# A change to a kernel

A Trainium2 kernel in raw Bass. Each change is traced through the code before it is run; then its result is given, and at the end why.

## The inputs

From the reference program:

~~~python
D_MODEL = 2048
BATCH = 1
SEQ = 256
DEPTH = 2
HEAD_DIM = 64
A_Q_HEADS = D_MODEL // (2 * HEAD_DIM)
A_KV_HEADS = 2
A_WINDOW = 128
B_HEADS = D_MODEL // (2 * HEAD_DIM)
C_HEADS = D_MODEL // HEAD_DIM
C_PAIRS = ((128, 1), (512, 4), (2048, 16))
BLOCK = 128
D_FF = ((8 * D_MODEL // 3 + 255) // 256) * 256
N_EVEN = (DEPTH + 1) // 2
N_ODD = DEPTH // 2
EVEN_IN = (A_Q_HEADS + 2 * A_KV_HEADS + 3 * B_HEADS) * HEAD_DIM
EVEN_OUT = (A_Q_HEADS + B_HEADS) * HEAD_DIM
ODD_IN = 3 * C_HEADS * HEAD_DIM
ODD_OUT = C_HEADS * HEAD_DIM
RMS_EPS = 1e-6
kernel_name = 'hybrid_swa_sink_stickbreak_dilated'
_drawn_inputs = setup_inputs
def setup_inputs(seed: int = 0) -> dict:
    key = jax.random.key(seed)
    ks = jax.random.split(key, 15)
    def normal(k, shape, scale):
        return jax.random.normal(k, shape, jnp.float32) * scale
    out_scale = (2.0 * DEPTH) ** -0.5
    return {
        'x': normal(ks[0], (BATCH, SEQ, D_MODEL), 1.0),
        'attn_norm': 1.0 + normal(ks[1], (DEPTH, D_MODEL), 0.1),
        'ffn_norm': 1.0 + normal(ks[2], (DEPTH, D_MODEL), 0.1),
        'even_w_in': normal(ks[3], (N_EVEN, D_MODEL, EVEN_IN), D_MODEL ** -0.5),
        'even_q_norm': 1.0 + normal(ks[4], (N_EVEN, HEAD_DIM), 0.1),
        'even_k_norm': 1.0 + normal(ks[5], (N_EVEN, HEAD_DIM), 0.1),
        'even_sinks': normal(ks[6], (N_EVEN, A_Q_HEADS), 0.5),
        'even_w_out': normal(ks[7], (N_EVEN, EVEN_OUT, D_MODEL), EVEN_OUT ** -0.5 * out_scale),
        'odd_w_in': normal(ks[8], (N_ODD, D_MODEL, ODD_IN), D_MODEL ** -0.5),
        'odd_q_norm': 1.0 + normal(ks[9], (N_ODD, HEAD_DIM), 0.1),
        'odd_k_norm': 1.0 + normal(ks[10], (N_ODD, HEAD_DIM), 0.1),
        'odd_w_out': normal(ks[11], (N_ODD, ODD_OUT, D_MODEL), ODD_OUT ** -0.5 * out_scale),
        'ffn_w_gate': normal(ks[12], (DEPTH, D_MODEL, D_FF), D_MODEL ** -0.5),
        'ffn_w_up': normal(ks[13], (DEPTH, D_MODEL, D_FF), D_MODEL ** -0.5),
        'ffn_w_down': normal(ks[14], (DEPTH, D_FF, D_MODEL), D_FF ** -0.5 * out_scale),
    }
def setup_inputs(seed=0):
    import zlib
    import numpy as np
    out = dict(_drawn_inputs(seed))
    spreads = {}
    factors = {'even_q_norm': 6.21,
     'even_k_norm': 5.646,
     'even_sinks': 23.683,
     'odd_q_norm': 4.162,
     'odd_k_norm': 4.096}
    for name, (base, spread) in spreads.items():
        noise = np.random.default_rng([zlib.crc32(name.encode()), seed]).standard_normal(out[name].shape)
        drawn = base * np.exp(spread * noise) if base else spread * noise
        out[name] = __import__('jax').numpy.asarray(drawn.astype(out[name].dtype))
    for name, factor in factors.items():
        out[name] = (out[name] * factor).astype(out[name].dtype)
    return out
~~~

## The kernel

This version passes the check below. Parts that the changes do not touch are left out, as marked.

~~~python
from contextlib import ExitStack, contextmanager
import numpy as np
import concourse.bass as bass
from concourse import mybir
F32 = mybir.dt.float32
F32R = mybir.dt.float32r
U16 = mybir.dt.uint16
ALU = mybir.AluOpType
ACT = mybir.ActivationFunctionType
AX_X = mybir.AxisListType.X
P = 128
HD = 64
GROUP = 8
NB = 512
CHUNK = 4 * NB
HALF = CHUNK // 2
RAW = 4
SPLIT = 4
AHEAD = 3
EPS = 1e-6
NEG = -1e30
S384 = 3 * P
PAIRS = GROUP // 2
VISITS_A = ((4, (), (0, 1)), (12, (0,), (2, 3)), (20, (1, 2), (4, 5)), (28, (3, 4), (6, 7)), (36, (5, 6), ()), (38, (7,), ()))
CHAINS_A = ((4, 9), (8, 13), (12, 17), (16, 21), (20, 25), (24, 29), (28, 33), (31, 36))
VISITS_B = ((40, 44, 47, 51, 54, 58, 62, 66, 70, 73, 76), (0, 1, 2, 3, None, 4, 5, 6, 7), 2)
TURN_A = (7, 9, 11, 13, 15, 17, 19, 20)
class Count:
    def __init__(self):
        self.c, self.per, self.i = 0, 0, None
    def past(self, n):
        return self.i is not None or self.c >= n
    def value(self, more=0, unit=1):
        at = (self.c + more) * unit
        return at if self.i is None else self.i * (self.per * unit) + at
    def slot(self, ring, more=0):
        assert self.per % ring == 0
        return (self.c + more) % ring
    def turn(self, ring, more=0, plus=0, unit=1):
        at = ((self.c + more) // ring + plus) * unit
        return at if self.i is None else self.i * (self.per // ring * unit) + at
# ... lines 42 to 46 left out
        self.xT = Count()
# ... lines 48 to 51 left out
        self.pair = Count()
        self.hT = Count()
        self.kt = Count()
        self.sets = [Count(), Count()]
    @contextmanager
    def loop(self, eng, rounds, sets=(0, 0), **per):
        known = {"half": self.half, "chunk": self.chunk, "norm": self.norm, "qkT": self.qkT, "pair": self.pair,
                 "hT": self.hT, "kt": self.kt}
        every = [(v, per.get(k, 0)) for k, v in known.items()] + list(zip(self.sets, sets))
        start = [v.c for v, _ in every]
        with eng.Fori(0, rounds) as i:
            for v, k in every:
                v.i, v.per = (i, k) if k else (None, 0)
            yield i
            for (v, k), c in zip(every, start):
                assert v.c == c + k, (v.c, c, k)
                v.i, v.c, v.per = None, c + rounds * k, 0
# ... lines 69 to 81 left out
def visit_steps(pv, qk, scored):
    gone = min(pv, default=0)
    return ([("pv", j, gone, scored) for j in pv] + [("qk", j, gone, scored) for j in qk]
            + [(what, j, gone, scored) for j in pv for what in ("hi", "lo")])
def chain_steps(j, t, at, merge):
    return [(what, j, 0, 0) for what, k in (("score", at), ("scale", at + 1), ("words", at + 2),
                                            ("merge low", merge), ("merge high", merge + 1)) if k == t]
def steps_a(t):
    out, scored = [], 0
    for v, pv, qk in VISITS_A:
        scored += len(qk)
        if v == t:
            out += visit_steps(pv, qk, scored)
    for j, (at, merge) in enumerate(CHAINS_A):
        out += chain_steps(j, t, at, merge)
    return out
# ... lines 98 to 132 left out
def decoder_kernel(nc, widths, x_in, attn_norm, ffn_norm, even_w_in, even_q_norm, even_k_norm, even_sinks,
                   even_w_out, odd_w_in, odd_q_norm, odd_k_norm, odd_w_out, w_gate, w_up, w_down,
                   consts, bias_in, out):
    _, SEQ, D = x_in.shape
    FF = w_gate.shape[2]
    MT = SEQ // P
    KT = D // P
    JB = D // NB
    FB = FF // NB
    FK = FF // P
    NA = even_sinks.shape[1]
    NC = D // HD
    CG = NC // GROUP
    assert MT == 2 and KT == 16 and JB == 4 and NA == 2 * GROUP and FF % NB == 0
    AQ, AK = NA * HD, 2 * HD
    OFF, at = {}, 0
# ... lines 149 to 151 left out
    BIG = ("b_keep", "b_mask", "tri", "ones")
    CONSTS = len(widths) - 1 - len(BIG) + 8 + 1
    HALVES = 4 + 8 * 8 + 2 * 4 * 8 + 3 * CG * 8 + 2 * (2 * FB * 8 + FK * 2)
    BQ = AQ + 2 * AK
    with ExitStack() as ctx:
        def sb(name, shape, dt, stack=ctx):
            return stack.enter_context(nc.sbuf_tensor(name, shape, dt))
        def sem(name):
            return ctx.enter_context(nc.semaphore(name))
# ... lines 161 to 163 left out
        w_lo = sb("w_lo", [P, SPLIT, HALF], F32R)
        xT_hi = sb("xT_hi", [P, KT, SEQ], F32R)
        xT_lo = sb("xT_lo", [P, KT, SEQ], F32R)
        x = sb("x", [P, MT, D], F32)
        with ExitStack() as s1:
            stage_hi = sb("stage_hi", [P, 4, SEQ], F32R, s1)
            stage_lo = sb("stage_lo", [P, 4, SEQ], F32R, s1)
            hT = sb("hT", [P, FK, SEQ], F32, s1)
            silu_g = sb("silu_g", [P, MT, NB], F32, s1)
            hid = sb("hid", [P, MT, NB], F32, s1)
            words = sb("words", [P, 2, MT, NB], U16, s1)
            wordsT = sb("wordsT", [P, 2, 4, SEQ], U16, s1)
        oT_hi = sb("oT_hi", [P, KT, SEQ], F32R)
        oT_lo = sb("oT_lo", [P, KT, SEQ], F32R)
        q_nat = sb("q_nat", [P, MT, NB], F32)
        k_nat = sb("k_nat", [P, MT, NB], F32)
        v_nat = sb("v_nat", [P, MT, NB], F32)
        qT = sb("qT", [P, 4, SEQ], F32)
        kT = sb("kT", [P, 4, SEQ], F32)
        sq = sb("sq", [P, MT, NB], F32)
        n_words = sq[:, :, :].rearrange("p m n -> p (m n)").bitcast(U16).rearrange("p (w m n) -> p w m n", w=2, m=MT)
# ... lines 185 to 197 left out
        ident = c["ident"]
        gains = sb("gains", [P, 2 * 2 * KT], F32)
        qk_gain = sb("qk_gain", [P, 4], F32)
        sinks = sb("sinks", [P, NA], F32)
        sumsq = sb("sumsq", [P, MT, JB], F32)
        msq = sb("msq", [P, MT], F32)
        rstd = sb("rstd", [P, MT], F32)
        hsum = sb("hsum", [P, MT * GROUP], F32)
        hrstd = sb("hrstd", [P, MT * GROUP], F32)
        smax = sb("smax", [P, 2, 2], F32)
        nmax = sb("nmax", [P, 2, 2], F32)
        den = sb("den", [P, 2, 2], F32)
        sink_e = sb("sink_e", [P, 2, 2], F32)
        rden = sb("rden", [P, 2, 2], F32)
        acc = [ctx.enter_context(nc.psum_tensor(f"acc{i}", [P, NB], F32)) for i in range(4)]
        work_all = ctx.enter_context(nc.psum_tensor("work", [P, 4, NB], F32))
        work = [work_all[:, i, :] for i in range(4)]
        down_bank = [work[0:2], acc[0:2], work[2:4], acc[2:4]]
        raw_loaded = [sem(f"raw_loaded{i}") for i in range(RAW)]
        first_loaded = sem("first_loaded")
        third_loaded = sem("third_loaded")
        zeros_made = sem("zeros_made")
        const_loaded = sem("const_loaded")
        big_loaded = sem("big_loaded")
        x_loaded = [sem(f"x_loaded{j}") for j in range(JB)]
        gain_loaded = sem("gain_loaded")
        bias_loaded = [sem(f"bias_loaded{i}") for i in range(2)]
        hi_ready = sem("hi_ready")
        lo_ready = sem("lo_ready")
        half_used = sem("half_used")
        acc_free = [sem(f"acc_free{i}") for i in range(2)]
        gainT_done = sem("gainT_done")
        gains_ready = sem("gains_ready")
        x_ready = sem("x_ready")
        xT_done = sem("xT_done")
        xhi_ready = sem("xhi_ready")
        xT_ready = sem("xT_ready")
        first_hi = sem("first_hi")
        first_lo = sem("first_lo")
        sumsq_ready = sem("sumsq_ready")
        msq_ready = sem("msq_ready")
        rstd_ready = sem("rstd_ready")
        hsum_ready = sem("hsum_ready")
        hrstd_ready = sem("hrstd_ready")
        normed = sem("normed")
        qkT_done = sem("qkT_done")
        qkT_ready = sem("qkT_ready")
        s_done = sem("s_done")
        s_ready = sem("s_ready")
        p_made = sem("p_made")
        mid_done = sem("mid_done")
        pt_ready = sem("pt_ready")
        pt_merged = sem("pt_merged")
        log_ready = sem("log_ready")
        mid_ready = sem("mid_ready")
        tri_made = sem("tri_made")
        thi_ready = sem("thi_ready")
        tlo_ready = sem("tlo_ready")
        o_done = sem("o_done")
        ohi_ready = sem("ohi_ready")
        oT_ready = sem("oT_ready")
        words_ready = sem("words_ready")
        p_split = sem("p_split")
        n_split = sem("n_split")
        n_turned = sem("n_turned")
        n_merged = sem("n_merged")
        n_ready = sem("n_ready")
        p_turned = [sem(f"p_turned{i}") for i in range(2)]
        wordsT_loaded = sem("wordsT_loaded")
        hT_ready = sem("hT_ready")
        shi_ready = sem("shi_ready")
# ... lines 269 to 281 left out
        stored = sem("stored")
        def xT_banks(j, pair):
            return (work[0:2], work[2:4], acc[0:2])[j % 2 if pair is None else pair]
        def heads_view(t):
            return t.rearrange("p m (h d) -> p (m h) d", d=HD)
        k_dup = k_nat[:, 0, :].rearrange("p (m n) -> p m n", m=MT)
        def score_banks(j):
            b0 = 2 * (j % 2)
            return work_all[:, b0:b0 + 2, 0:S384]
        def out_banks(j):
            b0 = 2 * (j % 2)
            return work_all[:, b0:b0 + 2, S384:NB]
        def cut(t):
            return t.rearrange("p h (b k) -> p h b k", k=P)[:, :, 0:3:2, :]
        def for_cut(t):
            return t[:, :].unsqueeze(1).unsqueeze(1).broadcast_to([P, 2, 2, P])
        def load_x(eng, j):
            eng.dma_start(x[:, :, j * NB:(j + 1) * NB],
                          x_in[0].rearrange("(m p) n -> p m n", p=P)[:, :, j * NB:(j + 1) * NB]
                          ).then_inc(x_loaded[j], 16)
        def taken_out(eng, n):
            for free, taken in zip(acc_free, n.sets):
                if taken.past(1):
                    eng.wait_ge(free, taken.value())
        TURNS_B = ((19, (29, 32), 35, q_nat, qT, NA // 2), (32, (38, 39), None, k_nat, kT, NA // 2),
                   (41, (53, 54), 55, q_nat, qT, NA // 2 + PAIRS), (49, (56, 57), None, k_nat, kT, NA // 2 + PAIRS))
        def walk(eng, e):
# ... lines 309 to 311 left out
            def half(**what):
                e.half(**what)
                n.half.c += 1
            def evacuate(dst, acc_set, pairs=0):
                e.evacuate(dst, acc_set, pairs)
                n.sets[acc_set].c += 1
            def xT(gain, j, needs=None, pair=None):
                e.xT(gain, j, needs, pair)
                n.xT.c += 1
            def norm_b(t):
                e.norm_b(t)
                n.norm.c += 1
            def qkT(src, dst, gain, gone=0):
                e.qkT(src, dst, gain, gone)
                n.qkT.c += 1
            def attend(slots, k, kind, kt0, layer_c=None, kv=None):
                steps = steps_a(k) if kind == "soft" else [step + (0,) for step in steps_at(slots, k)]
                for what, j, gone, scored in steps:
                    e.attend(what, j, gone, kind, kt0, layer_c, kv, scored)
                if k == slots[0][-1] + 1:
                    n.pair.c += sum(v is not None for v in slots[1])
            def nat_words(src, plain=False):
                e.nat_words(src, plain)
                n.turn.c += 1
# ... lines 336 to 356 left out
            def needed(x0, k):
                return (first_lo, 1) if x0 + k == 0 else (xT_ready, x0 + k // 2 + 1)
            def block(acc_set, src=(xT_hi, xT_lo), extra=None, first=False, added=None):
                x0 = n.xT.c // JB * JB if n.xT.c % JB else n.xT.c - JB
                for k in range(8):
                    half(src=src, kts=(2 * k, 2 * k + 1), acc_set=acc_set, start=k == 0, stop=k == 7,
                         needs=needed(x0, k) if first else None, added=added)
                    if extra:
                        extra(k)
            def residual(banks):
                e.residual(banks)
                n.x.c += 1
            def down_residual(j, behind=0):
                e.down_residual(j, behind)
                n.x.c += 1
            def rms(step):
                if 0 <= step < JB:
                    e.squares(step)
                if step == JB:
                    e.rms()
                    n.rms.c += 1
            def stick(t):
                attend(VISITS_B, t, "stick", NA // 2)
                for i, (words, merges, scale, src, dst, scored) in enumerate(TURNS_B):
                    if t in merges:
                        (e.nat_merge if dst is qT else e.key_merge)(dst, merges.index(t), i + 2, scored)
                    if t == scale:
                        e.nat_scale(HD ** -0.5, i + 2)
                    if t == words:
                        nat_words(src, True)
            def out_projection(gain, kind):
                src = (oT_hi, oT_lo)
                p0 = n.pair.c // (KT) * KT
# ... lines 390 to 414 left out
            def feed_forward(layer):
                x0 = n.x.c
                def with_gate(k):
                    if k == 1:
                        xT(2 + layer, 3, x0)
                    rms(k - 2)
# ... lines 421 to 426 left out
                def hidden(j, k):
                    if k == 1:
                        e.hidden_words()
                    if k == 3:
                        e.hidden_turn()
                    if k == 7:
                        e.hidden(j)
                        n.hT.c += 1
                def ff_block(j, extra=None):
                    block(0, extra=lambda k: hidden(j, k))
                    e.gate(0)
                    n.sets[0].c += 1
                    block(1, extra=extra)
                    e.up(1)
                    n.sets[1].c += 1
                def stage(kt, slot):
                    e.stage(kt, slot)
                    n.kt.c += 1
# ... lines 445 to 447 left out
                def rows(at, tiles=4, start=False):
                    for t in range(tiles):
                        half(down=0, stage=t, start=start and t == 0)
                        if start:
                            hidden(FB - 1, 2 * t)
                        stage(at + t + 1, (t + 1) % 4)
                        half(down=1, stage=t, start=start and t == 0)
                        if start:
                            hidden(FB - 1, 2 * t + 1)
# ... lines 457 to 484 left out
            def with_a_queries(k):
                if k in (1, 3):
                    xT(0, 2 + k // 2)
                rms(k - 3)
# ... lines 489 to 537 left out
            def with_queries(k):
                if k == 0:
                    down_residual(3, 1)
                if k == 1:
                    xT(1, 2, x0, pair=1)
                if k == 3:
                    xT(1, 3, x0 + 1, pair=0)
                rms(k - 2)
# ... lines 546 to 559 left out
        def nothing(*args, **named):
            return None
# ... lines 562 to 580 left out
        def _(sp):
            n = Counts()
            def chunk(src, tiles=None):
                if n.chunk.past(RAW):
                    sp.wait_ge(lo_ready, n.chunk.value(1 - RAW, unit=2))
                s = n.chunk.slot(RAW)
                dst = raw[:, s, :]
                if tiles:
                    dst = dst.rearrange("p (t n) -> p t n", t=tiles)
                sp.dma_start(dst, src).then_inc(raw_loaded[s], 16)
                n.chunk.c += 1
            def columns(w, cols, which=range(KT // 4), after=None):
                wv = w.rearrange("(c t p) n -> c p t n", t=4, p=P)
                for k in which:
                    chunk(wv[k][:, :, cols], 4)
                    if after and k in after:
                        after[k]()
            turned, turned_nat = Count(), Count()
            def turn_nat():
                turned_nat.c += 1
                sp.wait_ge(n_split, turned_nat.c)
                if turned_nat.c > 1:
                    sp.wait_ge(n_merged, 2 * (turned_nat.c - 1))
                sp.dma_start_transpose(n_wordsT[:, :, :, :, :].rearrange("p w m t q -> p (w m t) q"),
                                       n_words.rearrange("p w m n -> p (w m n)")).then_inc(n_turned, 16)
            def turn_weights():
                turned.c += 1
                b = (turned.c - 1) % 2
                sp.wait_ge(p_split, turned.c)
                if turned.c > 2:
                    sp.wait_ge(pt_merged, 2 * (turned.c - 2))
                sp.dma_start_transpose(p_wordsT[:, b, :, :, :].rearrange("p w h (k q) -> p (w h k) q", q=P),
                                       p_words[:, b, :, :, :].rearrange("p w h k -> p (w h k)")
                                       ).then_inc(p_turned[b], 16)
                if turned.c + 2 <= bias_in.shape[0]:
                    load_bias(turned.c + 1)
            def load_bias(s):
                if s >= 2:
                    sp.wait_ge(max_made, s - 1)
                sp.dma_start(bias[:, s % 2, :, :], bias_in[s]).then_inc(bias_loaded[s % 2], 16)
            def after(turns, chunks):
                return {k: turns[c] for k, c in chunks if c in turns}
            def out_projection(w, turns={}):
                for which in (range(3), [3]):
                    for j in range(JB):
                        first = 3 * j if len(which) == 3 else 12 + j
                        columns(w, slice(j * NB, (j + 1) * NB), which,
                                after(turns, [(k, first + i) for i, k in enumerate(which)]))
            def feed_forward(layer):
                with n.loop(sp, FB, chunk=8) as j:
                    columns(w_gate[layer], bass.ds(j * NB, NB))
                    columns(w_up[layer], bass.ds(j * NB, NB))
                with n.loop(sp, FK // 4 - 1, chunk=4) as j:
                    for t in range(4):
                        chunk(w_down[layer][bass.ds(j * (4 * P) + t * P, P), :])
                for t in (FK - 4, FK - 3):
                    chunk(w_down[layer][t * P:(t + 1) * P, :])
                rest = w_down[layer][(FK - 2) * P:, :].rearrange("(t p) n -> p t n", p=P)
                for b in range(2):
                    chunk(rest[:, :, b * HALF:(b + 1) * HALF], 2)
# ... lines 641 to 643 left out
            def in_halves(k, loaded, after_first=None):
                for h in range(2):
                    sp.dma_start(raw[:, k, h * HALF:(h + 1) * HALF].rearrange("p (t n) -> p t n", t=2),
                                 first[2 * k + h][:, :, 0:NB]).then_inc(loaded if h == 0 else raw_loaded[k], 16)
                    if h == 0 and after_first:
                        after_first()
                n.chunk.c += 1
            in_halves(0, first_loaded, lambda: load_x(sp, 1))
            for k in range(1, KT // 4):
                if k == 1:
                    in_halves(1, third_loaded)
# ... lines 655 to 690 left out
            def begin():
                for name in widths:
                    if name not in BIG and name != "ident":
                        pool.dma_start(c[name][:, :],
                                       consts[:, OFF[name]:OFF[name] + widths[name]]).then_inc(const_loaded, 16)
                for col, g in enumerate((even_q_norm, even_k_norm, odd_q_norm, odd_k_norm)):
                    for r in range(2):
                        pool.dma_start(qk_gain[r * HD:(r + 1) * HD, col:col + 1],
                                       g.rearrange("a d -> d a")).then_inc(const_loaded, 16)
                pool.dma_start(sinks[:, :], even_sinks[0:1, :].broadcast_to([P, NA])).then_inc(const_loaded, 16)
                pool.wait_ge(const_loaded, 16 * CONSTS)
            def rms():
                pool.wait_ge(msq_ready, e.n.rms.value(1))
                pool.tensor_tensor(rstd[:, :], msq[:, :], c["half"][:, 0:MT], ALU.pow).then_inc(rstd_ready, 1)
            def norm_b(t):
                pool.wait_ge(hsum_ready, e.n.norm.value(1))
                w = GROUP if t is k_dup else MT * GROUP
                pool.tensor_tensor(hrstd[:, 0:w], hsum[:, 0:w], c["half"][:, 0:w], ALU.pow).then_inc(hrstd_ready, 1)
# ... lines 709 to 725 left out
        def _(act):
            def split(more):
# ... lines 728 to 733 left out
                else:
                    act.wait_ge(raw_loaded[r // 2], n.half.turn(2 * RAW, more, plus=1, unit=16))
                if n.half.i is not None or n.half.c + more >= SPLIT:
                    act.wait_ge(half_used, n.half.value(more + 1 - SPLIT))
                act.activation(w_hi[:, s, :], raw[:, r // 2, (r % 2) * HALF:(r % 2 + 1) * HALF],
                               ACT.Copy).then_inc(hi_ready, 1)
            def begin():
                for r, g in ((0, attn_norm), (2 * KT, ffn_norm)):
                    act.dma_start(s_buf[r:r + 2 * KT, 0, 0:P],
                                  g.rearrange("l (t p) -> (l t) p", p=P)).then_inc(gain_loaded, 16)
                act.preload_act_table_set("natural_log_exp_and_others")
                act.wait_ge(gainT_done, 1)
                act.activation(gains[:, :], work[3][:, 0:4 * KT], ACT.Copy).then_inc(gains_ready, 1)
                act.wait_ge(gains_ready, 1)
            def evacuate(dst, acc_set, pairs):
# ... lines 749 to 754 left out
                    act.wait_ge(n_split, n.turn.c)
                elif n.qkT.past(1):
                    act.wait_ge(qkT_done, n.qkT.value())
                for m in range(MT):
                    last = act.activation(dst[:, m, :], acc[2 * acc_set + m][:, :], ACT.Copy, scale=rstd[:, m:m + 1])
                last.then_inc(acc_free[acc_set], 1)
            def nat_merge(dst, w, turn, scored):
                if w == 0:
                    act.wait_ge(n_turned, 16 * turn)
                    act.wait_ge(s_done, scored)
                whole = dst[:, :, :].rearrange("p t s -> p (t s)").bitcast(U16).rearrange(
                    "p (t m q w) -> p t m q w", t=4, m=MT, w=2)
                for m in range(MT):
                    last = act.activation(whole[:, :, m, :, w], n_wordsT[:, w, m, :, :], ACT.Copy)
                last.then_inc(n_merged, 1)
            def nat_scale(by, turn):
                act.wait_ge(n_merged, 2 * turn)
                act.activation(qT[:, :, :], qT[:, :, :], ACT.Copy, scale=by).then_inc(n_ready, 1)
            def evacuate_kv(acc_set):
                act.wait_ge(half_used, e.n.half.value())
                act.wait_ge(rstd_ready, 1)
                for m in range(MT):
                    for g in range(2):
                        for r in range(2):
                            act.activation(k_dup[:, m, (2 * g + r) * HD:(2 * g + r + 1) * HD],
                                           acc[2 * acc_set + m][:, g * HD:(g + 1) * HD], ACT.Copy,
                                           scale=rstd[:, m:m + 1])
                    last = act.activation(v_nat[:, m, 0:AK], acc[2 * acc_set + m][:, AK:2 * AK], ACT.Copy,
                                          scale=rstd[:, m:m + 1])
                last.then_inc(acc_free[acc_set], 1)
            def first_tiles():
                act.wait_ge(xT_done, 1)
                for kt in range(2):
                    last = act.activation(xT_hi[:, kt, :], xT_banks(0, None)[0][:, kt * SEQ:(kt + 1) * SEQ],
                                          ACT.Copy, scale=gains[:, kt:kt + 1])
                last.then_inc(first_hi, 1)
            def xT_high(gain, j, needs, pair):
                act.wait_ge(xT_done, e.n.xT.value(1))
                for t in range(0 if e.n.xT.c else 2, 4):
                    kt = 4 * j + t
                    last = act.activation(xT_hi[:, kt, :],
                                          xT_banks(j, pair)[t // 2][:, (t % 2) * SEQ:(t % 2 + 1) * SEQ],
                                          ACT.Copy, scale=gains[:, gain * KT + kt:gain * KT + kt + 1])
                last.then_inc(xhi_ready, 1)
            def squares(j):
                n = e.n
                if n.rms.c == 0:
                    act.wait_ge(x_loaded[j], 16)
                else:
                    act.wait_ge(x_ready, n.x.c - JB + j + 1)
                if n.rms.c or j:
                    act.wait_ge(sumsq_ready, n.rms.c * JB + j)
                for m in range(MT):
                    waste = (t_buf, p_buf)[m][:, :, :].rearrange("p a b -> p (a b)")[:, 0:NB]
                    last = act.activation(waste, x[:, m, j * NB:(j + 1) * NB], ACT.Square,
                                          accum_out=sumsq[:, m, j:j + 1])
                last.then_inc(sumsq_ready, 1)
            def qkT(src, dst, gain, gone):
                act.wait_ge(qkT_done, e.n.qkT.value(1))
                if e.n.qkT.c == 0 and e.n.qkT.i is None:
                    act.wait_ge(qgain_made, 1)
                banks = work[2:4] if dst is kT else work[0:2]
                if src is k_dup:
                    banks = banks[0:1]
                scale = qk_gain[:, gain:gain + 1]
                for b, bank in enumerate(banks):
                    last = act.activation(dst[:, 2 * b:2 * b + 2, :].rearrange("p a b -> p (a b)"), bank[:, :],
                                          ACT.Copy, scale=scale)
                last.then_inc(qkT_ready, 1)
            def attend(what, j, gone, kind, kt0, slope, kv, scored=None):
                n = e.n
                pair = n.pair.value(j + 1)
                before = n.pair.value(j) if n.pair.past(1) or j else None
                two = kind == "soft"
                if what == "hi":
                    act.wait_ge(o_done, pair)
                    if two:
                        act.wait_ge(s_done, n.pair.value(scored))
                    dst = oT_hi[:, bass.ds(kt0 + j, 1), :].rearrange("p a (m q) -> p (a m) q", m=MT)
                    act.activation(dst, out_banks(j), ACT.Copy).then_inc(ohi_ready, 1)
                soft = pair if kv is not None else pair - NA // 2
                if what in ("merge low", "merge high"):
# ... lines 837 to 841 left out
                    act.activation(whole[:, :, w], p_wordsT[:, b, w, :, :].rearrange("p h k -> p (h k)"),
                                   ACT.Copy).then_inc(pt_merged, 1)
                if (what, kind) == ("rest", "stick"):
                    if pair == NA // 2 + 1:
                        act.wait_ge(big_loaded, 16 * len(BIG))
                        act.activation(tri_r[:, :], c["tri"][:, :], ACT.Copy).then_inc(tri_made, 1)
                    act.wait_ge(mid_ready, pair)
                    act.activation(t_hi[:, :, :], t_buf[:, :, :], ACT.Copy).then_inc(thi_ready, 1)
                if (what, kind) == ("mid", "stick"):
                    act.wait_ge(s_ready, pair)
# ... lines 852 to 864 left out
                if (what, kind) == ("qk", "stick"):
# ... lines 866 to 869 left out
                    act.wait_ge(abs_ready, k)
                    act.activation(s_buf[:, :, :], s_buf[:, :, :], ACT.Exp, scale=-1.0).then_inc(exp_ready, 1)
                    act.wait_ge(exp_ready, k)
                    act.activation(s_buf[:, :, :], s_buf[:, :, :], ACT.Ln, bias=1.0).then_inc(log_ready, 1)
            def gate(acc_set):
                n = e.n
                act.wait_ge(half_used, n.half.value())
                act.wait_ge(rstd_ready, n.rms.value())
                if n.sets[1].past(1):
                    act.wait_ge(acc_free[1], n.sets[1].value())
                for m in range(MT):
                    last = act.activation(silu_g[:, m, :], acc[2 * acc_set + m][:, :], ACT.Silu,
                                          scale=rstd[:, m:m + 1])
                last.then_inc(acc_free[acc_set], 1)
            def hidden_turn():
                n = e.n
                act.wait_ge(words_ready, n.hT.value(1))
                act.nop(nofuse=True)
                for w in range(2):
                    for m in range(MT):
                        act.dma_start_transpose(wordsT[:, w, :, m * P:(m + 1) * P],
                                                words[:, w, m, :]).then_inc(wordsT_loaded, 16)
            def stage(kt, t):
                n = e.n
                act.wait_ge(hT_ready, n.hT.value())
                if n.kt.past(4):
                    act.wait_ge(half_used, n.half.value(-4))
                act.activation(stage_hi[:, t, :], hT[:, bass.ds(kt, 1), :].rearrange("p a b -> p (a b)"),
                               ACT.Copy).then_inc(shi_ready, 1)
            e = Steps(begin=begin, first_tiles=first_tiles, first_split=split, half=lambda **w: split(AHEAD), evacuate=evacuate,
                      evacuate_kv=evacuate_kv, xT=xT_high, squares=squares, qkT=qkT, attend=attend,
                      gate=gate, hidden_turn=hidden_turn, stage=stage, nat_merge=nat_merge, nat_scale=nat_scale)
            walk(act, e)
        @block.vector
        def _(dve):
            def split(more):
                n = e.n
                if n.half.i is None and n.half.c + more >= HALVES:
                    return
                s, r = n.half.slot(SPLIT, more), n.half.slot(2 * RAW, more)
                dve.wait_ge(hi_ready, n.half.value(more + 1))
                dve.tensor_tensor(w_lo[:, s, :], raw[:, r // 2, (r % 2) * HALF:(r % 2 + 1) * HALF],
                                  w_hi[:, s, :].bitcast(F32), ALU.subtract).then_inc(lo_ready, 1)
            def begin():
                dve.memset(q_nat[:, 0, 0:2 * P], 0.0).then_inc(zeros_made, 1)
            def first_split(k):
                if k < AHEAD - 1:
                    split(k)
            def evacuate_kv(acc_set):
                dve.wait_ge(const_loaded, 16 * CONSTS)
                dve.tensor_scalar(qk_gain[:, 0:1], qk_gain[:, 0:1], HD ** -0.5, None, ALU.mult)
                dve.scalar_tensor_tensor(out=qk_gain[:, 2:3], in0=qk_gain[:, 2:3], scalar=HD ** -0.5,
                                         in1=qk_gain[:, 3:4], op0=ALU.mult, op1=ALU.mult).then_inc(qgain_made, 1)
            def nat_words(src, plain):
                n = e.n
                if n.norm.c <= 3:
                    return
                dve.wait_ge(normed, n.norm.value())
                if n.turn.c:
                    dve.wait_ge(n_turned, 16 * n.turn.c)
                pairs = src[:, :, :].rearrange("p m n -> p (m n)").bitcast(U16).rearrange("p (n w) -> p n w", w=2)
                for w in range(2):
                    last = dve.tensor_copy(n_words[:, w, :, :].rearrange("p m n -> p (m n)"), pairs[:, :, w])
                last.then_inc(n_split, 1)
            def first_tiles():
                dve.wait_ge(first_hi, 1)
                for kt in range(2):
                    last = dve.scalar_tensor_tensor(
                        out=xT_lo[:, kt, :], in0=xT_banks(0, None)[0][:, kt * SEQ:(kt + 1) * SEQ],
                        scalar=gains[:, kt:kt + 1], in1=xT_hi[:, kt, :].bitcast(F32), op0=ALU.mult, op1=ALU.subtract)
                last.then_inc(first_lo, 1)
            def key_merge(dst, w, turn, scored):
                if w == 0:
                    dve.wait_ge(n_turned, 16 * turn)
                    dve.wait_ge(s_done, scored)
                whole = dst[:, :, :].rearrange("p t s -> p (t s)").bitcast(U16).rearrange(
                    "p (t m q w) -> p t m q w", t=4, m=MT, w=2)
                for m in range(MT):
                    last = dve.tensor_copy(whole[:, :, m, :, w], n_wordsT[:, w, m, :, :])
                last.then_inc(n_merged, 1)
            def xT_low(gain, j, needs, pair):
                dve.wait_ge(xhi_ready, e.n.xT.value(1))
                for t in range(0 if e.n.xT.c else 2, 4):
                    kt = 4 * j + t
                    last = dve.scalar_tensor_tensor(
                        out=xT_lo[:, kt, :], in0=xT_banks(j, pair)[t // 2][:, (t % 2) * SEQ:(t % 2 + 1) * SEQ],
                        scalar=gains[:, gain * KT + kt:gain * KT + kt + 1], in1=xT_hi[:, kt, :].bitcast(F32),
                        op0=ALU.mult, op1=ALU.subtract)
                last.then_inc(xT_ready, 1)
            def rms():
                k = e.n.rms.value(1)
                dve.wait_ge(sumsq_ready, k * JB)
                dve.tensor_reduce(msq[:, :], sumsq[:, :, :], AX_X, ALU.add).then_inc(sum_made, 1)
                dve.wait_ge(sum_made, k)
                dve.tensor_scalar(msq[:, :], msq[:, :], 1.0 / D, EPS, ALU.mult, ALU.add).then_inc(msq_ready, 1)
            def norm_a(t):
                k = e.n.norm.value(1)
                v = heads_view(t)
                w = v.shape[1]
                sqv = sq[:, :, :].rearrange("p m n -> p (m n)")[:, 0:w * HD].rearrange("p (h d) -> p h d", d=HD)
                taken_out(dve, e.n)
                if e.n.turn.c:
                    dve.wait_ge(n_turned, 16 * e.n.turn.c)
                dve.tensor_tensor(sqv, v, v, ALU.mult).then_inc(sq_made, 1)
                dve.wait_ge(sq_made, k)
                dve.tensor_reduce(hsum[:, 0:w], sqv, AX_X, ALU.add).then_inc(hsum_made, 1)
                dve.wait_ge(hsum_made, k)
                dve.tensor_scalar(hsum[:, 0:w], hsum[:, 0:w], 1.0 / HD, EPS, ALU.mult, ALU.add).then_inc(hsum_ready, 1)
            def norm_b(t):
                v = heads_view(t)
                w = v.shape[1]
                dve.wait_ge(hrstd_ready, e.n.norm.value(1))
                dve.tensor_tensor(v, v, hrstd[:, 0:w].unsqueeze(2).broadcast_to([P, w, HD]),
                                  ALU.mult).then_inc(normed, 1)
            def attend(what, j, gone, kind, kt0, slope, kv, scored=None):
                n = e.n
                pair = n.pair.value(j + 1)
                soft = pair if kv is not None else pair - NA // 2
# ... lines 988 to 1000 left out
                if what == "score":
# ... lines 1002 to 1021 left out
                    last.then_inc(s_ready, 1)
                if (what, kind) == ("scale", "soft"):
                    dve.wait_ge(p_made, soft)
                    if kv is not None:
# ... lines 1026 to 1034 left out
                if what == "words":
# ... lines 1036 to 1042 left out
                    last.then_inc(p_split, 1)
                if (what, kind) == ("scale", "stick"):
                    stick = pair - NA // 2
                    dve.wait_ge(log_ready, stick)
# ... lines 1047 to 1056 left out
            def partial(banks, j):
                n = e.n
                dve.wait_ge(half_used, n.half.value())
                dve.wait_ge(sumsq_ready, n.rms.value(unit=JB))
                for m in range(MT):
                    xs = x[:, m, j * NB:(j + 1) * NB]
                    last = dve.tensor_tensor(xs, banks[m][:, :], xs, ALU.add)
                last.then_inc(acc_free[j % 2], 1)
            def residual(banks):
                n = e.n
                j = n.x.c % JB
                dve.wait_ge(half_used, n.half.value())
                for s in range(2):
                    dve.wait_ge(acc_free[s], n.sets[s].value())
                for m in range(MT):
                    xs = x[:, m, j * NB:(j + 1) * NB]
                    last = dve.tensor_tensor(xs, banks[m][:, :], xs, ALU.add)
                last.then_inc(x_ready, 1)
            def down_residual(j, behind):
                n = e.n
                final = n.x.c >= 3 * JB
                halves = n.x.c // (2 * JB) * 2 + j // 2
                dve.wait_ge(sumsq_ready, n.rms.value(unit=JB))
                for m in range(MT):
                    at = MT * (j % 2) + m
# ... lines 1082 to 1091 left out
            def up(acc_set):
                n = e.n
                dve.wait_ge(half_used, n.half.value())
                dve.wait_ge(acc_free[0], n.sets[0].value())
                if n.hT.past(1):
                    dve.wait_ge(words_ready, n.hT.value())
                for m in range(MT):
                    last = dve.scalar_tensor_tensor(out=hid[:, m, :], in0=acc[2 * acc_set + m][:, :],
                                                    scalar=rstd[:, m:m + 1], in1=silu_g[:, m, :],
                                                    op0=ALU.mult, op1=ALU.mult)
                last.then_inc(acc_free[acc_set], 1)
            def hidden_words():
                n = e.n
                dve.wait_ge(acc_free[1], n.sets[1].value())
                if n.hT.past(1):
                    dve.wait_ge(wordsT_loaded, n.hT.value(unit=4 * 16))
                pairs = hid[:, :, :].rearrange("p m n -> p (m n)").bitcast(U16).rearrange("p (n w) -> p n w", w=2)
                for w in range(2):
                    last = dve.tensor_copy(words[:, w, :, :].rearrange("p m n -> p (m n)"), pairs[:, :, w])
                last.then_inc(words_ready, 1)
            def hidden(j):
                n = e.n
                dve.wait_ge(wordsT_loaded, n.hT.value(1, unit=4 * 16))
                pairs = hT[:, bass.ds(j * 4, 4), :].rearrange("p a q -> p (a q)").bitcast(U16)
                for w in range(2):
                    last = dve.tensor_copy(pairs.rearrange("p (n w) -> p n w", w=2)[:, :, w],
                                           wordsT[:, w, :, :].rearrange("p a q -> p (a q)"))
                last.then_inc(hT_ready, 1)
            def stage(kt, t):
                dve.wait_ge(shi_ready, e.n.kt.value(1))
                dve.tensor_tensor(stage_lo[:, t, :], hT[:, bass.ds(kt, 1), :].rearrange("p a b -> p (a b)"),
                                  stage_hi[:, t, :].bitcast(F32), ALU.subtract).then_inc(slo_ready, 1)
# ... lines 1124 to 1129 left out
        def _(pe):
            scored_soft = Count()
            def keep_busy(times):
                for _ in range(times):
                    pe.matmul(acc[0][:, 0:P], q_nat[:, 0, 0:P], q_nat[:, 0, P:2 * P], start=True, stop=True)
            def begin():
                pe.wait_ge(zeros_made, 1)
                keep_busy(11)
                pe.wait_ge(gain_loaded, 16 * 3)
                pe.transpose(work[3][:, 0:4 * KT], s_buf[0:4 * KT, 0, 0:P],
                             ident[0:4 * KT, 0:4 * KT]).then_inc(gainT_done, 1)
            def three(out_ps, x_hi, x_lo, wh, wl, start, stop):
                pe.matmul(out_ps, x_hi, wh, start=start, stop=False)
                pe.matmul(out_ps, x_hi, wl, start=False, stop=False)
                return pe.matmul(out_ps, x_lo, wh, start=False, stop=stop)
            def half(src=None, kts=None, acc_set=None, start=False, stop=False, width=NB, needs=None,
# ... lines 1146 to 1162 left out
                else:
                    if down == 0:
                        pe.wait_ge(slo_ready, n.kt.value(-staged_since))
                    if start:
                        pe.wait_ge(acc_free[down], n.sets[down].value())
# ... lines 1168 to 1176 left out
            def four_by_two(src, banks, tiles=4):
                for t in range(tiles):
                    for m in range(MT):
                        at = (t % 2) * SEQ + m * P
                        last = pe.transpose(banks[t // 2][:, at:at + P], src(m, t), ident[:, :])
                return last
            def xT(gain, j, needs, pair):
                n = e.n
                if needs is None:
                    pe.wait_ge(x_loaded[j], 16)
                else:
                    pe.wait_ge(x_ready, needs)
                if n.xT.c >= 2:
                    pe.wait_ge(xT_ready, n.xT.c - 1)
                if n.xT.c == 1:
                    pe.wait_ge(gains_ready, 1)
                four_by_two(lambda m, t: x[:, m, (4 * j + t) * P:(4 * j + t + 1) * P],
                            xT_banks(j, pair)).then_inc(xT_done, 1)
            def qkT(src, dst, gain, gone):
                n = e.n
                pe.wait_ge(normed, n.norm.value())
                if dst is kT and n.pair.past(1):
                    pe.wait_ge(oT_ready, n.pair.value())
                if dst is qT and scored_soft.c:
                    pe.wait_ge(max_made, gone + 2)
                    pe.wait_ge(oT_ready, gone)
                banks = work[2:4] if dst is kT else work[0:2]
                four_by_two(lambda m, t: src[:, m, t * P:(t + 1) * P], banks,
                            2 if src is k_dup else 4).then_inc(qkT_done, 1)
# ... lines 1206 to 1277 left out
_INS = ['x', 'attn_norm', 'ffn_norm', 'even_w_in', 'even_q_norm', 'even_k_norm', 'even_sinks', 'even_w_out',
        'odd_w_in', 'odd_q_norm', 'odd_k_norm', 'odd_w_out', 'ffn_w_gate', 'ffn_w_up', 'ffn_w_down']
def kernel(**inputs):
# ... lines 1281 to 1287 left out
    for name, a in [(name, inputs[name]) for name in _INS] + [('consts', consts), ('bias', bias)]:
        a = _np.ascontiguousarray(a)
        arrays[f"in_{name}_dram"] = a
        args.append(nc.dram_tensor(f"in_{name}_dram", a.shape, _mybir.dt.from_np(a.dtype), kind="ExternalInput").ap())
    args.append(nc.dram_tensor("out_0_dram", inputs['x'].shape, _mybir.dt.float32, kind="ExternalOutput").ap())
# ... lines 1293 to 1296 left out
~~~

## The check

Each version is built for the chip and then run in the instruction-level simulator with its race detector on. The run must end, and the outputs must be finite and agree with the reference within bounds. A version can fail by a data race, a semaphore race, a deadlock, NaN or inf, wrong values, a read of memory that it has not written, or a refusal by the build. The simulator fills memory that was never written with NaN and refuses most reads of bytes that still belong to an earlier tile.

## Change 1, to the kernel above

~~~diff
--- before.py
+++ after.py
@@ -232,7 +232,6 @@
         xT_done = sem("xT_done")
         xhi_ready = sem("xhi_ready")
         xT_ready = sem("xT_ready")
-        first_hi = sem("first_hi")
         first_lo = sem("first_lo")
         sumsq_ready = sem("sumsq_ready")
         msq_ready = sem("msq_ready")
@@ -785,17 +784,15 @@
             def first_tiles():
                 act.wait_ge(xT_done, 1)
                 for kt in range(2):
-                    last = act.activation(xT_hi[:, kt, :], xT_banks(0, None)[0][:, kt * SEQ:(kt + 1) * SEQ],
-                                          ACT.Copy, scale=gains[:, kt:kt + 1])
-                last.then_inc(first_hi, 1)
+                    act.activation(xT_hi[:, kt, :], xT_banks(0, None)[0][:, kt * SEQ:(kt + 1) * SEQ],
+                                   ACT.Copy, scale=gains[:, kt:kt + 1]).then_inc(xhi_ready, 1)
             def xT_high(gain, j, needs, pair):
                 act.wait_ge(xT_done, e.n.xT.value(1))
                 for t in range(0 if e.n.xT.c else 2, 4):
                     kt = 4 * j + t
-                    last = act.activation(xT_hi[:, kt, :],
-                                          xT_banks(j, pair)[t // 2][:, (t % 2) * SEQ:(t % 2 + 1) * SEQ],
-                                          ACT.Copy, scale=gains[:, gain * KT + kt:gain * KT + kt + 1])
-                last.then_inc(xhi_ready, 1)
+                    act.activation(xT_hi[:, kt, :],
+                                     xT_banks(j, pair)[t // 2][:, (t % 2) * SEQ:(t % 2 + 1) * SEQ],
+                                     ACT.Copy, scale=gains[:, gain * KT + kt:gain * KT + kt + 1]).then_inc(xhi_ready, 1)
             def squares(j):
                 n = e.n
                 if n.rms.c == 0:
@@ -932,8 +929,8 @@
                     last = dve.tensor_copy(n_words[:, w, :, :].rearrange("p m n -> p (m n)"), pairs[:, :, w])
                 last.then_inc(n_split, 1)
             def first_tiles():
-                dve.wait_ge(first_hi, 1)
                 for kt in range(2):
+                    dve.wait_ge(xhi_ready, kt + 1)
                     last = dve.scalar_tensor_tensor(
                         out=xT_lo[:, kt, :], in0=xT_banks(0, None)[0][:, kt * SEQ:(kt + 1) * SEQ],
                         scalar=gains[:, kt:kt + 1], in1=xT_hi[:, kt, :].bitcast(F32), op0=ALU.mult, op1=ALU.subtract)
@@ -948,9 +945,9 @@
                     last = dve.tensor_copy(whole[:, :, m, :, w], n_wordsT[:, w, m, :, :])
                 last.then_inc(n_merged, 1)
             def xT_low(gain, j, needs, pair):
-                dve.wait_ge(xhi_ready, e.n.xT.value(1))
                 for t in range(0 if e.n.xT.c else 2, 4):
                     kt = 4 * j + t
+                    dve.wait_ge(xhi_ready, e.n.xT.value(unit=4) + t + 1)
                     last = dve.scalar_tensor_tensor(
                         out=xT_lo[:, kt, :], in0=xT_banks(j, pair)[t // 2][:, (t % 2) * SEQ:(t % 2 + 1) * SEQ],
                         scalar=gains[:, gain * KT + kt:gain * KT + kt + 1], in1=xT_hi[:, kt, :].bitcast(F32),
~~~

### Trace

1. The hunks, in order:
   - The semaphore `first_hi` is removed.
   - ACT `first_tiles` increments `xhi_ready` on each of its two activations, where it gave one `first_hi` for both.
   - ACT `xT_high` increments `xhi_ready` once per tile, where it did so once per call. Its source is `xT_banks(j, pair)` and its destination `xT_hi[:, kt, :]`.
   - DVE `first_tiles` waits `xhi_ready >= kt + 1` before each tile, in place of one wait on `first_hi`.
   - DVE `xT_low` waits `e.n.xT.value(unit=4) + t + 1` before each tile, in place of one wait per call.
   - Shapes, pools and destination slices are unchanged.

2. Is any use of `first_hi` left? The printed uses were its declaration, ACT `first_tiles` and DVE `first_tiles`, and all three are changed. `needed` uses `first_lo` and `xT_ready`, which both stay. PE `half` is partly left out and cannot be searched. In `block` its needs argument comes from `needed`, so no printed line asks for the removed name.

3. Are the counts right?
   - ACT `first_tiles` gives 1 and 2, and DVE `first_tiles` waits for 1 and 2.
   - For the call with `e.n.xT.c == 0`, `range(2, 4)` gives two more increments, reaching 3 and 4. The waits are 0 + 2 + 1 = 3 and 0 + 3 + 1 = 4.
   - For c = 1, ACT runs t = 0..3, reaching 5 to 8. The waits are 4 + 0 + 1 = 5 up to 8.
   - At a middle call, c = 7, the increments reach 29 to 32, and the waits are 28 + 1 up to 28 + 4.
   - With two layers, and four column groups before attention and four before the feed forward, the last call would have c = 15. Its increments reach 61 to 64, and its waits are 61 to 64.

   The counts meet exactly.

4. Could `value(unit=4)` take the loop form? `known` in `loop` lists half, chunk, norm, qkT, pair, hT and kt, plus the sets. `xT` is absent, so `self.xT.i` stays None and `value` returns `(c + more) * unit`. `n.xT.c += 1` follows `e.xT(...)`, so both engines see the count before the increment. No deadlock comes from the numbers.

5. Can a different increment meet one of the waits? All printed increments of `xhi_ready` come from ACT activations, and each is attached to the producing instruction. The Trainium skill's PSUM page describes the ScalarE queue as strict FIFO and says that engine-attached updates fire on completion. Value k therefore belongs to the k-th activation. The old code put `hi_ready` on successive activations in the same manner. There is no semaphore race here.

6. Is the SBUF data for each DVE tile ready? `xT_low` reads `xT_hi[:, kt, :]` for its own kt only, and waits for the activation that writes that tile. The next activation writes another kt, so the SBUF bytes are disjoint. `first_lo` and `xT_ready` still sit on the last DVE operation. That operation waits for the last ACT tile, so a PE reader that waits for them still finds all four `xT_hi` tiles written.

7. Is PSUM reused too early? PE `xT` waits `xT_ready >= n.xT.c - 1` before it transposes into a bank pair again. That increment comes after the final DVE tile, which waited for the final ACT tile. Both sets of reads precede the rewrite as before, so the question closes on `pe.wait_ge(xT_ready, n.xT.c - 1)`.

8. Which banks do ACT and DVE read at once inside a call? The source is `xT_banks(j, pair)[t // 2][:, (t % 2) * SEQ:(t % 2 + 1) * SEQ]`.
   - SEQ is 256, so one fp32 tile is 1024 bytes, and a `[P, NB]` bank of 2048 bytes holds two tiles.
   - Tiles t = 0 and 1 share one bank, and tiles t = 2 and 3 share the next.

   In the old code DVE waited for `last` of the whole ACT group. DVE started on a bank only after ACT had finished both halves of it.

9. The first trip under the new code, in `first_tiles`, bank work[0]:
   - ACT reads columns 0:256 for kt = 0, and on completion `xhi_ready` becomes 1.
   - ACT goes straight on to kt = 1, reading columns 256:512 of work[0], with no wait between.
   - DVE passes `wait_ge(xhi_ready, 1)` and reads columns 0:256 of work[0].

   Does anything order the DVE read of kt = 0 against the ACT read of kt = 1? DVE waits for 1 and not 2, and ACT waits for nothing from DVE. Nothing orders them. Both cover all 128 partitions, so all four quadrants are shared.

10. Does it matter that both are reads of disjoint columns? The Trainium skill's page on PSUM says that two different engines on the same bank × quadrant at once raise `PSUM_COLLISION`. It includes a ScalarE read against a VectorE read, and disjoint columns too. The pair is therefore a real bank conflict, although no byte is changed by either.

11. Do the other trips repeat it?
    - In the c = 0 call, t = 2 and 3 share work[1]. DVE reads t = 2 after value 3 while ACT reads t = 3.
    - For c = 1, DVE reads t = 0 after value 5 while ACT reads t = 1 in work[2], and t = 2 overlaps t = 3 in work[3].
    - For pair=2, the same holds in acc[0] and acc[1].

    It recurs in every call. Across banks, t = 0 or 1 on DVE against t = 2 or 3 on ACT is harmless.

12. Is the overlap likely in time? ACT starts the odd tile right after the even one, and it takes some hundreds of nanoseconds for 256 columns. DVE is released at the even tile's completion, so unless DVE is busy elsewhere the two streams overlap. In the old code the `first_tiles` group was exactly the two tiles of work[0], and the rest of the first call was exactly work[1]. That division by bank is what the new per-tile waits break.

13. Weighing: the counts, the SBUF dependencies and the PSUM reuse all close. The open fault is the unordered ACT and DVE access to one PSUM bank, met first in `first_tiles` on work[0]. Values would stay right in a model that ignores banks, so the remaining doubt is whether the detector treats two reads of one bank as a conflict. The forecast is a PSUM bank conflict reported as a data race.

Verdict before the run: it fails with a data race (chance of passing: 30 in 100).

### Result

The version failed with a data race.

~~~text
PsumBankConflict: PSUM bank conflict (core 0): DVE READ(work) and the earlier Activation READ(work) both use PSUM bank 4, partitions 0-31, and nothing orders them: the earlier instruction is Activation instruction #5 and engine DVE is only synchronized with Activation instructions through #4.
Prior Instruction I-800 : ACT Activation out=[dt.float32r@xT_hi_set+256:[[4096, 128], [1, 256]]] in=[dt.float32@work_set+256:[[2048, 128], [1, 256]], 0, dt.float32@gains_set+1:[[64, 128], [1, 1]], 0] func=ActivationFunctionType.Copy  update:S[xhi_ready]++1
Current Instruction I-3066 : DVE TensorScalarPtr wait:S[xhi_ready]>=1 out=[dt.float32r@xT_lo_set:[[4096, 128], [1, 256]]] in=[dt.float32@work_set:[[2048, 128], [1, 256]], dt.float32@gains_set:[[64, 128], [1, 1]], dt.float32@xT_hi_set:[[4096, 128], [1, 256]]] op0=AluOpType.mult reverse0=False op1=AluOpType.subtract reverse1=False apply_transpose=False is_tensor_scalar_addr=False is_scalar_tensor_tensor=True is_tensor_tensor_scan=False negate_second_output=False 
~~~

## Trying a fix

Step 9 found this pair: I-800 reads `work` at offset 256, I-3066 at offset 0 after `xhi_ready` 1, both in PSUM bank 4; step 11 lists the repeats in `xT_low`. A repair can hold DVE until ACT finishes each bank's odd tile.

~~~diff
--- before.py
+++ after.py
@@ -930,6 +930,6 @@
                 last.then_inc(n_split, 1)
             def first_tiles():
+                dve.wait_ge(xhi_ready, 2)
                 for kt in range(2):
-                    dve.wait_ge(xhi_ready, kt + 1)
                     last = dve.scalar_tensor_tensor(
                         out=xT_lo[:, kt, :], in0=xT_banks(0, None)[0][:, kt * SEQ:(kt + 1) * SEQ],
@@ -948,5 +948,5 @@
                 for t in range(0 if e.n.xT.c else 2, 4):
                     kt = 4 * j + t
-                    dve.wait_ge(xhi_ready, e.n.xT.value(unit=4) + t + 1)
+                    dve.wait_ge(xhi_ready, e.n.xT.value(unit=4) + t // 2 * 2 + 2)
                     last = dve.scalar_tensor_tensor(
                         out=xT_lo[:, kt, :], in0=xT_banks(j, pair)[t // 2][:, (t % 2) * SEQ:(t % 2 + 1) * SEQ],
~~~

In `first_tiles` the wait is 2; in `xT_low` tiles 0 and 1 wait for 4c + 2 and tiles 2 and 3 for 4c + 4, so ACT has left each bank before DVE reads it. ACT reaches every count without DVE, which rules out a new cycle there. DVE may still overlap ACT across the two banks of a call, which is legal. The remaining risk is a left-out wait on `xhi_ready` that keeps the old count. Chance of passing: 91 in 100.

The patched version passed the check.

The pass confirms that waiting for a bank's second tile closes the conflict, and no left-out wait upset it; the patched version was not run on a chip. It cures the fault. It gives up the overlap inside a bank: no printed wait stops at an even tile's count now. "ACT reaches every count without DVE" is false across calls: ACT waits for `xT_done`, and PE first waits `pe.wait_ge(xT_ready, n.xT.c - 1)`, which DVE raises. The `xT_low` hunk was not tested alone.

## Why change 1 failed

The deciding rule is that two engines may not use one PSUM bank × quadrant unordered, even for two reads of disjoint columns; the Trainium skill's PSUM page states it. Before the change, increments on `last` alone protected these lines: one `first_hi`, and one `xhi_ready` per call.

By that page a chip is harmed too when the reads overlap: `PSUM_COLLISION`, status 1004, and mostly wrong data for the readers.

The trace in hindsight. The forecast was right. Step 9 decided it by naming the reported pair, step 10 supplied the rule, and both hold. Step 6 is loose: `first_lo` alone covers only `xT_hi` tiles 0 and 1, the two that the first `half` reads, while `xT_ready` covers all four.

That there are sixteen calls, and which `pair` most of them use, rests partly on left-out lines of `out_projection` and of the rest of `walk`. Step 2 could not search the left-out lines of `half`; the first message, which comes from a run, shows that the build went through.

The first result settles step 13's doubt: the detector does count two reads of one bank as a conflict. The unordered later trips of step 11 were not reached, since the check stopped at the first; the patched version ran those calls with each bank handed over whole.

To carry over. When one wait per group is split into a wait per tile between ScalarE and VectorE, check which tiles share a PSUM bank: reads of disjoint halves of one bank still need an order. For tiles that cover all partitions, either the second engine waits until the first has finished with the whole bank, or the first engine waits for the second engine's read before it uses that bank again.
